# A change to a kernel

A Trainium2 kernel in raw Bass. Each change is traced through the code before it is run; then its result is given, and at the end why.

## The inputs

From the reference program:

~~~python
D_MODEL = 1024
BATCH = 1
SEQ = 512
DEPTH = 1
CONV_W = D_MODEL // 2
N_HEADS = 8
HEAD_DIM = (D_MODEL - CONV_W) // N_HEADS
ATTN_W = N_HEADS * HEAD_DIM
IN_COLS = 3 * CONV_W + 3 * ATTN_W
CONV_K = 3
D_FF = 2816
PLE_DIM = 256
DILATED_PAIRS = ((128, 1), (512, 4), (2048, 16))
BLOCK = 128
EPS = 1e-6
MIX_WIDTH = D_MODEL
A_HEADS = 4
A_DV = MIX_WIDTH // 2 // A_HEADS
A_DK = A_DV // 2
B_HEADS = 4
B_DV = MIX_WIDTH // 2 // B_HEADS
B_DK = B_DV // 2
A_QK = A_HEADS * A_DK
A_V = A_HEADS * A_DV
B_QK = B_HEADS * B_DK
B_V = B_HEADS * B_DV
GLA_RANK = 16
GLA_GATE_TEMP = 16.0
CONV_W_2 = 3
CHUNK = 64
IN_WIDTHS = (2 * A_QK, A_V, A_V, 4 * A_HEADS, B_QK, B_QK, B_V, B_V, 2 * GLA_RANK)
IN_COLS_2 = 2 * A_QK + A_V + A_V + 4 * A_HEADS + B_QK + B_QK + B_V + B_V + 2 * GLA_RANK
_drawn_inputs = setup_inputs
def setup_inputs(seed=0):
    out = dict(first_inputs(seed))
    for name, value in second_inputs(seed + 1).items():
        if name != "x":
            out[name + "_2"] = value
    return out
def setup_inputs(seed=0):
    import zlib
    import numpy as np
    out = dict(_drawn_inputs(seed))
    spreads = {}
    factors = {'conv_b': 7.12,
     'ffn_conv_b': 8.0,
     'g_ple': 6.096,
     'mlstm_conv_b_2': 4.954,
     'mlstm_norm_2': 3.201,
     'gla_b_2': 34.865,
     'ffn_conv_b_2': 6.084,
     'gla_norm_2': 5.644}
    for name, (base, spread) in spreads.items():
        noise = np.random.default_rng([zlib.crc32(name.encode()), seed]).standard_normal(out[name].shape)
        drawn = base * np.exp(spread * noise) if base else spread * noise
        out[name] = __import__('jax').numpy.asarray(drawn.astype(out[name].dtype))
    for name, factor in factors.items():
        out[name] = (out[name] * factor).astype(out[name].dtype)
    return out
~~~

## The kernel

This version passes the check below. Parts that the changes do not touch are left out, as marked.

~~~python
from contextlib import ExitStack
import concourse.bass as bass
from concourse import mybir
F32 = mybir.dt.float32
F32R = mybir.dt.float32r
ALU = mybir.AluOpType
ACT = mybir.ActivationFunctionType
P = 128
T = 512
NT = T // P
D = 1024
DK = D // P
# ... lines 13 to 18 left out
H2 = 4
DV = 128
# ... lines 21 to 37 left out
NPRM = _param_columns()
class Stage:
    def __init__(self, sem, base):
        self.sem = sem
        self.base = base
UNITS = {}
def _unit_table():
# ... lines 45 to 51 stand in the diff
    return at
NU = _unit_table()
DOWN_TILES = (6, 6, 5, 5)
FB = 3
WB = 4
def tokens(j, n=1):
    return slice(j * P, (j + n) * P)
def build(nc, dram, out):
    ctx = ExitStack()
    with ctx:
# ... lines 62 to 70 left out
        KB = 1024
# ... lines 72 to 86 left out
        SQ = put("SQ", [P, 2, T], F32)
        RS = put("RS", [P, T], F32)
        PRM = put("PRM", [P, NPRM], F32)
        CST = put("CST", [P, 3, P], F32)
        COL = put("COL", [P, 256], F32)
        VA_at = base[0]
        VA = put("VA", [P, NT, H2, DV + 1], F32)
        STK = put("STK", [P, T], F32)
        SEL = put("SEL", [P, 8 * P], F32)
        NEG = put("NEG", [P, 2, P], F32)
        assert base[0] <= nc.sbuf_usable_end, (base[0], nc.sbuf_usable_end)
        IDENT, INVD, BONE = (CST[:, i, :] for i in range(3))
# ... lines 99 to 116 left out
        GH = put("GH", [P, DK, T], F32R, S_at)
        GL = put("GL", [P, DK, T], F32R, S_at + 16 * KB)
        R = S_at + 32 * KB
        VB = put("VB", [P, NT, CW], F32, R)
        YB = put("YB", [P, H2, T], F32, R + 8 * KB)
        AO = put("AO", [P, NT, CW], F32, R + 16 * KB)
        KQT = put("KQT", [P, 2, 2, T], F32, R + 24 * KB)
        XG = put("XG", [P, 2, T], F32, R + 32 * KB)
        SAB = put("SAB", [P, 2, 2, T], F32, R + 32 * KB)
# ... lines 126 to 132 left out
        NUM = put("NUM", [P, 2 * NT, DV + 1], F32, A_at + 17 * KB)
        YM = put("YM", [P, H2, T], F32, R + 24 * KB)
        ROWS = put("ROWS", [P, 4, T], F32, VA_at)
        WT = put("WT", [P, 2, 2, T], F32, R + 36 * KB)
# ... lines 137 to 142 stand in the diff
        def prm(name, i=0, rows=slice(0, P)):
            return PRM[rows, PCOLS[name] + i:PCOLS[name] + i + 1]
        def at(t, i, j=0, per=1):
            return t[:, per * i + j, :]
# ... lines 147 to 149 left out
        def ge(eng, s, v, more=0):
            if isinstance(s, Stage):
                s, more = s.sem, more + s.base
            eng.wait_ge(s, v + more)
        def wait(eng, s, i, per, v):
            if per * i + v > 0:
# ... lines 156 to 165 stand in the diff
        ROW = tuple(ROWS[0:8, i, :] for i in range(4))
        MROWS = (PAD[0:8, 1, 0:T], SQ[0:8, 0, :])
        EPS_C, EPS64_C, ONE_C = prm("eps", 0), prm("eps", 1), prm("eps", 2)
# ... lines 169 to 171 left out
        s_used = sem("s_used")
# ... lines 173 to 180 left out
        ALL = ("mix", "ffn", "ple", "mix2", "post", "ffn2", "fpost")
        SPLIT = tuple(n for n in ALL if n not in ("post", "fpost"))
# ... lines 183 to 186 left out
        s_gh, s_gl = stages("gh", SPLIT, DK), stages("gl", SPLIT, DK)
        s_sq, s_acc = stages("sq", ALL, DK), stages("acc", ALL, DK)
        s_ms, s_sd, s_rs = stages("ms", ALL, 1), stages("sd", ALL, 1), stages("rs", ALL, 1)
        s_z, s_zsq, s_hms, s_hsd, s_qk = (sem(f"s_{w}") for w in ("z", "zsq", "hms", "hsd", "qk"))
        s_v, s_rc, s_rcd = sem("s_v"), sem("s_rc"), sem("s_rcd")
# ... lines 192 to 199 left out
            FS["ffn"][w], FS["ffn2"][w] = Stage(s_chunk, 0), Stage(s_chunk, FC)
        s_pin, s_ph, s_pl, s_pgt, s_sg, s_pm, s_ppj, s_pp = (
            sem(f"s_{w}") for w in ("pin", "ph", "pl", "pgt", "sg", "pm", "ppj", "pp"))
# ... lines 203 to 208 stand in the diff
        s_ybr = sem("s_ybr")
        s_y2p = sem("s_y2p")
        STAB = (TMP[:, 2:4, :], STB)
# ... lines 212 to 216 left out
        (s_sel, s_row, s_rw8, s_gabs, s_stk, s_stt, s_cols, s_dup, s_msk, s_gpr, s_lax, s_la, s_xg, s_lm) = (
            sem(f"s_{w}") for w in ("sel", "row", "rw8", "gabs", "stk", "stt", "cols", "dup", "msk", "gpr", "lax",
                                      "la", "xg", "lm"))
        s_vb, s_aof, s_dd, s_ee, s_lv, s_gs, s_gb, s_sad, s_sao, s_go, s_oc, s_ybq = (
            sem(f"s_{w}") for w in ("vb", "aof", "dd", "ee", "lv", "gs", "gb", "sad", "sao", "go", "oc", "ybq"))
        s_apad, s_a1, s_a3, s_aqk, s_br, s_va, s_zero = (
            sem(f"s_{w}") for w in ("apad", "a1", "a3", "aqk", "br", "va", "zero"))
# ... lines 224 to 234 left out
        def _(sp):
            def load_x(k):
                sp.dma_start(X[:, k:k + 2, :], dram["x"][:, k:k + 2, :]).then_inc(s_xin[k // 2], 16)
            load_x(0)
            sp.dma_start(PRM[:], dram["params"]).then_inc(s_prm, 16)
            for u in range(NU):
# ... lines 241 to 243 left out
                sp.dma_start(RAW[:, slot, 0:width], dram["w"][u, :, 0:width]).then_inc(s_raw[slot], 16)
                if u < 3:
                    load_x(2 * u + 2)
                if u == 0:
                    sp.dma_start(CST[:], dram["consts"]).then_inc(s_cst, 16)
                if u == 3:
                    sp.dma_start(BT[:], dram["bias"]).then_inc(s_bt, 16)
# ... lines 251 to 255 left out
        def _(pool):
# ... lines 257 to 286 left out
            def over_rms(n, mix, done, tiles):
                ge(pool, s_rs[n], 1)
                pool.wait_ge(done, DK)
                for m in tiles:
                    nc.gpsimd.tensor_tensor(mix[:, m, :], mix[:, m, :], RS[:], ALU.mult).then_inc(s_mn, 1)
# ... lines 292 to 295 left out
        def _(pe):
# ... lines 297 to 300 left out
            def ready(u):
                pe.wait_ge(s_split, u + 1)
# ... lines 303 to 311 left out
            def col_unit(u, o, hi, lo, each=None):
                return col_tiles(u, range(DK), range(DK), o, hi, lo, each)
# ... lines 314 to 326 left out
            def row_unit(u, n, hi, lo, banks=4, each=None):
                s = u % NS
                if each is not None:
                    ge(pe, each, 2 * n + 2)
                for t in range(NT):
                    for kk in range(2):
                        k = 2 * n + kk
                        c = slice(kk * T, (kk + 1) * T)
                        ins = mm3(pb[banks + t], hi[:, k, tokens(t)], lo[:, k, tokens(t)], WH[:, s, c], WL[:, s, c],
                                  k == 0, k == DK - 1)
                return ins
# ... lines 338 to 362 left out
            for n in range(4):
                u = UNITS["v"][0] + n
                ready(u)
                if n == 0:
                    ge(pe, s_sd["mix"], 1)
                    pe.wait_ge(s_rcd, 1)
                row_unit(u, n, AH, AL).then_inc(s_used, 1)
# ... lines 370 to 435 left out
            for m in range(WB, DK):
                ready(UNITS["wo"][0] + m)
                ge(pe, s_x["ffn"], m - WB + 1)
                col_unit(UNITS["wo"][0] + m, pb[m % WB], YH, YL).then_inc(s_used, 1)
            def ffn(f, norm, down, free):
                S, u0 = FS[f], UNITS[f][0]
                def chunk(c):
                    for w, s in enumerate((S["pad"], S["up"])):
# ... lines 444 to 446 left out
                        col_unit(u, pb[2 * (c % FB) + w], AH, AL).then_inc(s_used, 1)
# ... lines 448 to 455 left out
                def down_tile(m):
                    k0 = 0
# ... lines 458 to 484 left out
            for m in range(DK):
                u = UNITS["pgate"][0] + m
                ready(u)
                if m == 1:
                    pe.wait_ge(s_pp, DK)
# ... lines 490 to 543 stand in the diff
                    kq = level(3 + m) if m < 6 else KQT[:, p, :, :]
                    for u in range(2):
                        c = slice(j * P + u * HD, j * P + (u + 1) * HD)
                        for hh in range(2):
                            r = slice(hh * HD, (hh + 1) * HD)
                            ins = nc.tensor.matmul(PS[u * HD:(u + 1) * HD, hh, m * HD:(m + 1) * HD],
                                                   kq[r, 0, c], kq[r, 1, c], start=True, stop=True)
# ... lines 551 to 553 left out
                for l, c in ((2, tokens(j)), (1, tokens(j ^ 1)), (0, slice(2 * P, T) if j < 2 else slice(0, 2 * P))):
                    kq = level(l)
# ... lines 556 to 560 left out
            def mix_step(n):
# ... lines 562 to 564 left out
                if j == 0:
                    if p:
                        pe.wait_ge(s_va, NT + 1)
                    else:
                        pe.wait_ge(s_aof, NT)
                for hh in range(2):
                    h = 2 * p + hh
                    for i in range(NT):
                        ins = nc.tensor.matmul(PS[:, 6 + hh, tokens(i)], SAB[:, n % 2, hh, tokens(i)],
# ... lines 574 to 591 stand in the diff
                if m >= 2:
                    pe.wait_ge(s_apad, m - 1)
                col_unit(u, pb[4 + m % 2], GH, GL).then_inc(s_used, 1)
            pe.wait_ge(s_apad, 4)
            pe.wait_ge(s_oc, 1)
            for n in range(4):
                u = UNITS["av"][0] + n
                ready(u)
                row_unit(u, n, GH, GL).then_inc(s_used, 1)
# ... lines 601 to 604 left out
            def stabilisers(h):
                if h == 0:
                    pe.wait_ge(s_zero, 32)
# ... lines 608 to 703 left out
            for m in range(WB, DK):
                ready(u0 + m)
                pe.wait_ge(s_mix, m - WB + 1)
                col_unit(u0 + m, pb[m % WB], YH, YL).then_inc(s_used, 1)
# ... lines 708 to 712 left out
        def _(act):
            n_ac = [0]
            def link(ins):
                n_ac[0] += 1
                ins.then_inc(s_ac, 1)
                act.wait_ge(s_ac, n_ac[0])
# ... lines 719 to 726 left out
            def norm_root(n, bank=6):
                ge(act, s_ms[n], 1)
                A(RS[:], pb[bank], ACT.Sqrt, bias=EPS_C).then_inc(s_sd[n].sem, 1)
            act.wait_ge(s_prm, 16)
            for k in range(DK):
                if k % 2 == 0:
                    act.wait_ge(s_xin[k // 2], 16)
                A(AH[:, k, :], X[:, k, :], ACT.Copy, scale=prm("g_mix", k)).then_inc(s_gh["mix"].sem, 1)
                if k >= 2:
                    ge(act, s_acc["mix"], k - 1)
                A(SQ[:, k % 2, :], X[:, k, :], ACT.Square).then_inc(s_sq["mix"].sem, 1)
            norm_root("mix")
            A(RC, pb[7][:, 0:NT], ACT.Sqrt, bias=EPS_C).then_inc(s_rcd, 1)
# ... lines 740 to 757 left out
            for t in range(NT):
                A(V[:, t, :], pb[4 + t], ACT.Copy, scale=RC[:, t:t + 1]).then_inc(s_v, 1)
# ... lines 760 to 768 left out
            def conv_square(j):
# ... lines 770 to 774 left out
                A(SQ[:, j % 2, :], YC[:, j, :], ACT.Square).then_inc(s_ycsq, 1)
# ... lines 776 to 780 left out
            for n in range(steps + 1):
# ... lines 782 to 786 left out
                if n >= 1:
# ... lines 788 to 792 left out
                    A(PT[:, m % 2, 0:w], pb[4 + m % 2][:, 0:w], ACT.Copy).then_inc(s_ptc, 1)
# ... lines 794 to 803 left out
            A(TMP[:, 3, :], pb[0], ACT.Sqrt, bias=EPS_C, scale=float(D) / CW).then_inc(s_ycsd, 1)
            for j in range(CK):
                act.wait_ge(s_yn, j + 1)
                A(YH[:, j, :], SC[:, j % 2, :], ACT.Copy).then_inc(s_ynh, 1)
            act.wait_ge(s_yt, 1)
            act.wait_ge(s_yl, CK)
            for b in range(CK):
                A(YH[:, CK + b, :], pb[4 + b], ACT.Copy, scale=prm("g_oa", b)).then_inc(s_yh, 1)
# ... lines 812 to 815 left out
            def ffn(f, norm, func, down):
                S = FS[f]
                norm_root(norm)
                def chunk(i, j):
# ... lines 820 to 826 left out
                    A(at(SH, i, j, 2), TMP[:, 2 + j, :], ACT.Copy).then_inc(S["sh"].sem, 1)
# ... lines 828 to 831 left out
                if f == "ffn":
                    ge(act, S["sl"], FC)
                    act.dma_start(PIN[:], dram["p"]).then_inc(s_pin, 16)
                    act.wait_ge(s_pin, 16)
                    for q in range(2):
                        A(PH[:, q, :], PIN[:, q, :], ACT.Copy).then_inc(s_ph, 1)
                def tile(i, j):
                    if f == "ffn":
                        norm_tile("ple", "g_ple", i, 2, j, AH)
                    else:
                        wait(act, s_used, i, 8, u0 + 4 * (j + 1))
                        norm_tile("fpost", None, i, 2, j, None, x=pb[4 + j], split=False)
                        A(at(MIX2, i, j, 2), pb[4 + j], ACT.Copy, scale=prm_at("fpost2", 0, i, 2, j)
# ... lines 845 to 848 left out
            for m in range(DK):
                if m % 4 == 3:
                    act.wait_ge(s_used, UNITS["pproj"][0] + m // 4 + 1)
                else:
                    act.wait_ge(s_ppj, m - m // 4 + 1)
# ... lines 854 to 860 stand in the diff
                    A(SG[:, m, :], TMP[:, m % 2, :], ACT.Sigmoid).then_inc(s_sg, 1)
                if m >= 2:
                    norm_tile("mix2", "pre2", (m - 2) // 2, 2, m % 2, GH)
# ... lines 864 to 885 stand in the diff
            link(A(ROW[2], ROW[1], ACT.Abs))
            link(A(ROW[2], ROW[2], ACT.Exp, scale=-1.0))
            def stack_rows():
                act.wait_ge(s_gabs, 2)
                for g, src in enumerate((ROW[2], ROW[1], SQ[rows, 1, :], ACC[rows, :])):
                    ins = A(STK[32 * g:32 * g + 8, :], src, ACT.Copy)
# ... lines 892 to 904 stand in the diff
                g, b = NL * p + l, (BIG + SMALL)[l]
                act.wait_ge(s_dd, g + 1)
                d = DIST[p][l % 2].rearrange("p d (n s w) -> p d n s w", s=2, w=b)
                A(d[:, :, :, 0, :], d[:, :, :, 0, :], ACT.Exp, scale=-1.0 / 16.0)
                A(d[:, :, :, 1, :], d[:, :, :, 1, :], ACT.Exp, scale=1.0 / 16.0).then_inc(s_ee, 1)
            def conv_first_tap(m):
                dst = (AQ if m < 2 else AK)[:, m % 2, :]
                act.wait_ge(s_apad, m + 1)
                A(dst, PAD[:, 0, 0:T], ACT.Identity, bias=prm("mcb", m), scale=prm("mcw", m)).then_inc(s_a1, 1)
# ... lines 914 to 917 left out
            def heads_out(p):
                act.wait_ge(s_go, NT * (p + 1))
                act.wait_ge(s_lv, NL * (p + 1))
                A(YB[:, 2 * p:2 * p + 2, :], PS[:, 6:8, :], ACT.Copy).then_inc(s_oc, 1)
            def far_copied(n):
                act.wait_ge(s_gb, n + 1)
                if n >= 2:
                    act.wait_ge(s_go, n - 1)
                A(SAB[:, n % 2, :, :], PS[:, 2:4, :], ACT.Copy).then_inc(s_sao, 1)
            for l in range(NL):
                decay_step(0, l)
            act.wait_ge(s_used, UNITS["ao"][0] + 4)
# ... lines 930 to 940 stand in the diff
                for m in taps.get(l, ()):
# ... lines 942 to 953 stand in the diff
            def high_gated(heads):
                for m in heads:
                    act.wait_ge(s_yg, m + 1)
                    A(YH[:, H2 + m, :], BR[:, m, :], ACT.Copy).then_inc(s_y2h, 1)
            def high_turned(heads):
                for m in heads:
                    act.wait_ge(s_y2t, H2 + m + 1)
                    A(YH[:, m, :], pb[TBANK[H2 + m]], ACT.Copy, scale=prm("mnorm", m)).then_inc(s_y2h, 1)
            def stabilisers_copied(h):
# ... lines 963 to 967 left out
                for d in range(2):
                    A(STAB[h % 2][:, d, :], pb[d], ACT.Copy).then_inc(s_bcc, 1)
# ... lines 970 to 976 left out
            for n in range(NT * H2 + 1):
                if n < NT * H2:
# ... lines 979 to 981 left out
                    for d in range(2):
# ... lines 983 to 987 left out
                        A(WT[:, n % 2, d, tokens(j)], WT[:, n % 2, d, tokens(j)], ACT.Exp).then_inc(s_w, 1)
# ... lines 989 to 1001 left out
                if n == 3 * H2 + 1:
# ... lines 1003 to 1006 left out
                    A(MSS[:, 0:3 * NT], MSS[:, 0:3 * NT], ACT.Sqrt, bias=EPS_C, scale=1.0 / DV).then_inc(s_gn, 1)
# ... lines 1008 to 1014 left out
            A(MSS[:, 3 * NT:], MSS[:, 3 * NT:], ACT.Sqrt, bias=EPS_C, scale=1.0 / DV).then_inc(s_gn, 1)
            high_turned(range(3, 4))
            for m in range(DK):
                act.wait_ge(s_used, UNITS["wo2"][0] + m + 1)
                norm_tile("post", None, m // 2, 2, m % 2, None, x=pb[m % WB], split=False)
                A(MIX[:, m, :], pb[m % WB], ACT.Copy, scale=prm("post2", m)).then_inc(s_mix, 1)
# ... lines 1021 to 1025 left out
        def _(dve):
            V_ = nc.vector
            n_vc = [0]
            def link(ins):
                n_vc[0] += 1
                ins.then_inc(s_vc, 1)
                dve.wait_ge(s_vc, n_vc[0])
            def low(n, gain, i, per, j, hi, lo):
                wait(dve, s_gh[n], i, per, j + 1)
                V_.scalar_tensor_tensor(at(lo, i, j, per), at(X, i, j, per), prm_at(gain, 0, i, per, j),
                                        at(hi, i, j, per).bitcast(F32), ALU.mult, ALU.subtract
                                        ).then_inc(s_gl[n].sem, 1)
            def add_square(n, i, per, j):
                wait(dve, s_sq[n], i, per, j + 1)
                if i == 0 and j == 0:
                    V_.tensor_copy(ACC[:], SQ[:, 0, :]).then_inc(s_acc[n].sem, 1)
                else:
                    wait(dve, s_acc[n], i, per, j)
                    V_.tensor_tensor(ACC[:], ACC[:], SQ[:, j % 2, :], ALU.add).then_inc(s_acc[n].sem, 1)
            def norm_reciprocal(n, columns=0):
                ge(dve, s_sd[n], 1)
                V_.reciprocal(RS[:], RS[:]).then_inc(s_rs[n].sem, 1)
                ge(dve, s_rs[n], 1)
                if columns:
                    dve.wait_ge(s_rcd, columns)
# ... lines 1051 to 1058 left out
            def normed(u):
# ... lines 1060 to 1062 left out
                V_.scalar_tensor_tensor((QT if u < CK else KT)[:, u % CK, :], TMP[:, u % 2, :],
                                        prm("qg" if u < CK else "kg"), r, ALU.mult, ALU.mult).then_inc(s_qk, 1)
            for u in range(8):
# ... lines 1066 to 1070 left out
                V_.tensor_tensor(TMP[:, u % 2, :], pb[u % 2], RS[:], ALU.mult).then_inc(s_z, 1)
# ... lines 1072 to 1074 left out
            def conv_c(j):
                dve.wait_ge(s_used, uc + 3 * j + 1)
                V_.tensor_tensor(TMP[:, 0, :], pb[(3 * j) % 2], RS[:], ALU.mult).then_inc(s_cuf, 1)
# ... lines 1078 to 1107 left out
            for n in range(steps + 3):
                if n < steps:
# ... lines 1110 to 1114 left out
                    V_.tensor_tensor_reduce(SC[:, n % 2, 0:w], pb[2 + n % 2][:, 0:w], BT[:, h, T - w:T], 1.0, -3e38,
                                            ALU.add, ALU.max, MX[:, n:n + 1]).then_inc(s_sc, 1)
# ... lines 1117 to 1148 left out
            for m in range(DK):
                dve.wait_ge(s_used, UNITS["wo"][0] + m + 1)
                V_.tensor_tensor(X[:, m, :], X[:, m, :], pb[m % WB], ALU.add).then_inc(s_x["ffn"].sem, 1)
# ... lines 1152 to 1156 left out
            def ffn(f, norm, down):
# ... lines 1158 to 1160 left out
                def up(i, j):
                    wait(dve, s_used, i, 4, u0 + 2 * j + 2)
                    wait(dve, S["sl"], i, 2, j - 1)
                    V_.tensor_tensor(TMP[:, 2 + j, :], pb[2 * ((2 * i + j) % FB) + 1], RS[:], ALU.mult).then_inc(S["up"].sem, 1)
                def chunk(i, j):
                    wait(dve, s_used, i, 4, u0 + 2 * j + 1)
                    wait(dve, S["t3"], i, 2, j - 1)
                    V_.tensor_tensor(PAD[:, j, o:o + T], pb[2 * ((2 * i + j) % FB)], RS[:], ALU.mult).then_inc(S["pad"].sem, 1)
# ... lines 1169 to 1173 left out
                    V_.scalar_tensor_tensor(t, PAD[:, j, 1:T + 1], prm_at("fcw" + sfx, FC, i, 2, j), t,
                                            ALU.mult, ALU.add).then_inc(S["ta"].sem, 1)
                    wait(dve, S["ta"], i, 2, j + 1)
                    V_.scalar_tensor_tensor(t, PAD[:, j, 2:T + 2], prm_at("fcw" + sfx, 2 * FC, i, 2, j), t,
                                            ALU.mult, ALU.add).then_inc(S["t3"].sem, 1)
# ... lines 1179 to 1212 left out
            for m in range(DK + 2):
                if m < DK:
# ... lines 1215 to 1217 left out
                    V_.tensor_tensor(TMP[:, m % 2, :], pb[m % 2], RS[:], ALU.mult).then_inc(s_pgt, 1)
                if 1 <= m <= DK:
# ... lines 1220 to 1223 left out
                    V_.tensor_tensor(X[:, n, :], X[:, n, :], SG[:, n, :], ALU.add).then_inc(s_x["mix2"].sem, 1)
                if m >= 2:
                    g4(m - 2)
            link(V_.memset(PAD[:, :, T + 1:T + 2], 0.0))
# ... lines 1228 to 1238 stand in the diff
                LF, IG, B, BRV = ROW[3], ROW[0], SQ[rows, 1, :], ACC[rows, :]
                CF, CB, MF, MB = ROW[2], ROW[1], *MROWS
                link(V_.scalar_tensor_tensor(LF, ROW[1], 0.0, ROW[2], ALU.min, ALU.subtract))
                V_.tensor_tensor_scan(B, LF, LF, 0.0, ALU.add, ALU.min)
                link(V_.tensor_tensor_scan(BRV[:, ::-1], LF[:, ::-1], LF[:, ::-1], 0.0, ALU.add, ALU.min))
                V_.tensor_tensor(CF, IG, B, ALU.subtract)
                link(V_.tensor_tensor(CB, IG, BRV, ALU.subtract))
                V_.tensor_tensor_scan(MF, CF, CF, 0.0, ALU.max, ALU.max)
# ... lines 1247 to 1283 stand in the diff
                b = (BIG + SMALL)[l]
# ... lines 1285 to 1291 stand in the diff
                own = [list(d.ap[0]), [2 * b, T // (2 * b)], [T + b, 2], [1, b]]
# ... lines 1293 to 1299 stand in the diff
                dve.wait_ge(s_used, UNITS["aqk"][0] + m + 1)
                if m:
                    dve.wait_ge(s_a3, m)
                V_.tensor_tensor(PAD[:, 0, 1:T + 1], pb[4 + m % 2], RS[:], ALU.mult).then_inc(s_apad, 1)
# ... lines 1304 to 1306 left out
                link(V_.scalar_tensor_tensor(dst, PAD[:, 0, 1:T + 1], prm("mcw", 4 + m), dst,
                                             ALU.mult, ALU.add))
                V_.scalar_tensor_tensor(dst, PAD[:, 0, 2:T + 2], prm("mcw", 8 + m), dst,
                                        ALU.mult, ALU.add).then_inc(s_a3, 1)
            masked = TMP[:, 0:2, 0:7 * HD]
            def near_summed(n):
                j = n % NT
                dve.wait_ge(s_gs, n + 1)
                V_.tensor_tensor(masked, PS[:, 0:2, 0:7 * HD],
                                 LM.rearrange("p (o m) -> p o m", o=1).to_broadcast([P, 2, 7 * HD]), ALU.mult
                                 ).then_inc(s_msk, 1)
                dve.wait_ge(s_msk, n + 1)
                dve.wait_ge(s_sao, n + 1)
                for u in range(2):
                    r = slice(u * HD, (u + 1) * HD)
                    ins = V_.tensor_reduce(SAB[r, n % 2, :, j * P + u * HD:j * P + (u + 1) * HD],
                                           masked[r].rearrange("p h (m c) -> p h c m", c=HD),
                                           mybir.AxisListType.X, ALU.add)
                ins.then_inc(s_sad, 1)
                dve.wait_ge(s_sad, n + 1)
            distance(0, 0)
            distance(0, 1)
            for l in range(NL):
# ... lines 1330 to 1343 stand in the diff
            for l in range(NL):
                decayed(1, l)
                if l + 2 < NL:
# ... lines 1347 to 1352 stand in the diff
                link(V_.tensor_tensor(scratch, y[:, h, :], y[:, h, :], ALU.mult))
                return V_.tensor_reduce(sums[:, NT * h:NT * h + NT], scratch.rearrange("p (i c) -> p i c", i=NT),
                                        mybir.AxisListType.X, ALU.add)
            def gated(h):
                for i in range(NT):
                    ins = V_.scalar_tensor_tensor(YM[:, h, tokens(i)], YM[:, h, tokens(i)],
                                                  MSS[:, NT * h + i:NT * h + i + 1], AO[:, i, tokens(h)],
# ... lines 1360 to 1370 left out
            dve.wait_ge(s_zero, 32)
            dve.wait_ge(s_go, 2 * NT)
            def exponents(n):
# ... lines 1374 to 1378 left out
                for d in range(2):
                    c = CG[:, j, d, h + H2 * d:h + H2 * d + 1]
                    V_.scalar_tensor_tensor(WT[:, n % 2, d, tokens(j)], STAB[h % 2][:, d, tokens(j)], c, NEG[:, d, :],
                                            ALU.add, ALU.add).then_inc(s_ad, 1)
# ... lines 1383 to 1410 left out
            def gate_read(m):
                dve.wait_ge(s_used, UNITS["br"][0] + m + 1)
                V_.tensor_tensor(BR[:, m, :], pb[7], RS[:], ALU.mult).then_inc(s_brr, 1)
# ... lines 1414 to 1454 left out
            for m in range(DK):
                dve.wait_ge(s_mn, m + 1)
                V_.tensor_tensor(X[:, m, :], X[:, m, :], MIX[:, m, :], ALU.add).then_inc(s_x["ffn2"].sem, 1)
# ... lines 1458 to 1465 left out
            for m in range(DK):
# ... lines 1467 to 1470 left out
                V_.tensor_tensor(X[:, m, :], X[:, m, :], MIX2[:, m, :], ALU.add).then_inc(s_x["fpost"].sem, 1)
def _masks(np):
# ... lines 1473 to 1479 left out
    log = np.where(seen > 0, np.log(np.maximum(seen, 1)), -1e30)
    slopes = 2.0 ** -(8.0 * np.arange(1, H1 + 1) / H1)
    bias = (log[:, None] - slopes[None, :, None] * np.maximum(dist, 0)[:, None]).astype(np.float32)
# ... lines 1483 to 1494 left out
def _column_units(np, w):
    k, c = w.shape
    return w.reshape(k // P, P, c // P, P).transpose(2, 1, 0, 3).reshape(c // P, P, k)
def _row_units(np, w):
    return w.reshape(4, 2, P, T).transpose(0, 2, 1, 3).reshape(4, P, 2 * T)
# ... lines 1500 to 1508 left out
def _layout(np, a):
# ... lines 1510 to 1512 left out
    conv = np.stack([_column_units(np, x) for x in (cc, cx, cb)], axis=1).reshape(12, P, UW)
    gate_up = lambda x, y: np.stack([_column_units(np, x), _column_units(np, y)], axis=1).reshape(2 * FC, P, UW)
    proj = _column_units(np, g("w_ple_proj")).reshape(2, 4, P, 2 * P).transpose(0, 2, 1, 3).reshape(2, P, UW)
    o = np.cumsum([0, 512, 512, 512, 16, 256, 256, 512, 512, 32])
    aqk, av, ao, ag, bq, bk, bv, br, blr = (w2[:, o[i]:o[i + 1]] for i in range(9))
    small = np.zeros((D, P), w2.dtype)
    small[:, 0:4], small[:, 4:8] = ag[:, 0:4], ag[:, 8:12]
    small[:, 32:36], small[:, 36:40] = ag[:, 4:8], ag[:, 12:16]
    small[:, 64:96] = blr
    ubk, ubq, ubv = _column_units(np, bk), _column_units(np, bq), _row_units(np, bv)
# ... lines 1523 to 1529 stand in the diff
    for d in range(2):
        gw[16 * d:16 * d + 16, :, d] = g("gla_w2_2")[d].reshape(16, 2, P)
    prm = np.zeros((P, NPRM), np.float32)
    def put(name, v, rows=slice(0, P)):
        prm[rows, PCOLS[name]:PCOLS[name] + v.shape[1]] = v
# ... lines 1535 to 1552 left out
def kernel(**inputs):
# ... lines 1554 to 1557 left out
    w, gw, prm = _layout(np, a)
    consts, bias, masks, sel, neg = _masks(np)
# ... lines 1560 to 1564 left out
    dram = {k: nc.dram_tensor(f"in_{k}", v.shape, F32, kind="ExternalInput").ap() for k, v in arrays.items()}
# ... lines 1566 to 1570 left out
~~~

## The check

Each version is built for the chip and then run in the instruction-level simulator with its race detector on. The run must end, and the outputs must be finite and agree with the reference within bounds. A version can fail by a data race, a semaphore race, a deadlock, NaN or inf, wrong values, a read of memory that it has not written, or a refusal by the build. The simulator fills memory that was never written with NaN and refuses most reads of bytes that still belong to an earlier tile.

## Change 1, to the kernel above

~~~diff
--- before.py
+++ after.py
@@ -45,7 +45,7 @@
     at = 0
     for name, n in (("qk", 8), ("v", 4), ("conv", 12), ("wo", 8), ("ffn", 2 * FC), ("down", 32),
                     ("pproj", 2), ("pgate", 8),
-                    ("bva", 2), ("small", 1), ("bvb", 2), ("kq0", 2), ("ao", 4), ("kq1", 2), ("aqk", 4), ("av", 4), ("br", 4),
+                    ("bva", 2), ("small", 1), ("k0", 1), ("bvb", 1), ("q0", 1), ("bvc", 1), ("ao", 4), ("kq1", 2), ("aqk", 4), ("av", 4), ("br", 4),
                     ("wo2", 8), ("ffn2", 2 * FC), ("down2", 32)):
         UNITS[name] = (at, n)
         at += n
@@ -137,6 +137,7 @@
         MIX = put("MIX", [P, DK, T], F32, S_at + 32 * KB)
         MIX2 = put("MIX2", [P, DK, T], F32, A_at)
         PS = ctx.enter_context(nc.psum_tensor("PS", [P, 8, T], F32))
+        CUMP = PS[:, 2:4, :]
         pb = [PS[:, i, :] for i in range(8)]
         def sem(name):
             return ctx.enter_context(nc.semaphore(name))
@@ -156,10 +157,8 @@
                 ge(eng, s, per * i + v)
         CG = COL[:, 0:128].rearrange("p (t g r) -> p t g r", t=NT, g=4)
         BSS, MSS, DN, NRM = COL[:, 128:144], COL[:, 144:160], COL[:, 164:172], COL[:, 172:204]
-        CUM = (XG, YB[:, 2:4, :])
         LOGS = (TMP[:, 0:2, :], AQ[:])
         MINS = (TMP[:, 2:4, :], AK[:])
-        GBANK = (2, 3, 0, 1)
         DIST = ((TMP[:, 2:4, :], AO[:, 0:2, :]), (TMP[:, 2:4, :], KQT[:, 0, :, :]))
         def level(l):
             return LVB[:, l, :, :] if l < 2 else LVS[:, l - 2, :, :]
@@ -203,6 +202,7 @@
         s_gr = sem("s_gr")
         s_gx = sem("s_gx")
         s_gm = sem("s_gm")
+        s_kqc, s_xgc = sem("s_kqc"), sem("s_xgc")
         s_brr, s_bsr, s_ym, s_yg = sem("s_brr"), sem("s_bsr"), sem("s_ym"), sem("s_yg")
         s_ysr = sem("s_ysr")
         s_num = sem("s_num")
@@ -490,54 +490,44 @@
                 if m >= 2:
                     pe.wait_ge(s_pgt, m - 1)
                 col_unit(u, pb[m % 2], AH, AL, s_gl["ple"] if m == 0 else None).then_inc(s_used, 1)
-            def key_query_units(pair, bank):
-                for n in range(2):
-                    u = UNITS[f"kq{pair}"][0] + n
-                    ready(u)
-                    col_unit(u, pb[bank + n], GH, GL).then_inc(s_used, 1)
+            def key_query_unit(name, n, bank):
+                u = UNITS[name][0] + n
+                ready(u)
+                col_unit(u, pb[bank], GH, GL).then_inc(s_used, 1)
             def decay_gates(pair):
-                for n in range(2):
-                    h = 2 * pair + n
-                    nc.tensor.matmul(pb[GBANK[h]], SAB[64:96, 1, 1, h * P:(h + 1) * P], SQ[64:96, 0, :],
+                for d in range(2):
+                    h = 2 * pair + d
+                    nc.tensor.matmul(pb[2 + d], SEL[64:96, h * P:(h + 1) * P], SQ[64:96, 0, :],
                                      start=True, stop=True).then_inc(s_gpr, 1)
+            def value_unit(name, n, k, each=None):
+                u = UNITS[name][0] + n
+                ready(u)
+                row_unit(u, k, GH, GL, each=each).then_inc(s_used, 1)
             ge(pe, s_sd["ple"], 1)
             for n in range(2):
-                u = UNITS["bva"][0] + n
-                ready(u)
-                row_unit(u, n, GH, GL, each=s_gl["mix2"]).then_inc(s_used, 1)
+                value_unit("bva", n, n, s_gl["mix2"])
             u = UNITS["small"][0]
             ready(u)
             pe.wait_ge(s_pgt, DK)
-            col_unit(u, pb[0], GH, GL, s_gl["mix2"]).then_inc(s_used, 1)
+            col_unit(u, pb[1], GH, GL, s_gl["mix2"]).then_inc(s_used, 1)
             statistic("mix2", True, bank=2)
-            for n in range(2, 4):
-                u = UNITS["bvb"][0] + n - 2
-                ready(u)
-                row_unit(u, n, GH, GL).then_inc(s_used, 1)
-                if n == 2:
-                    pe.wait_ge(s_row, 1)
-                    pe.wait_ge(s_sel, 16)
-                    ge(pe, s_sd["mix2"], 1)
-                    pe.wait_ge(s_rcd, 2)
-                    decay_gates(0)
-                    decay_gates(1)
-            pe.wait_ge(s_gr, H2)
-            key_query_units(0, 0)
+            key_query_unit("k0", 0, 0)
+            value_unit("bvb", 0, 2)
+            pe.wait_ge(s_row, 1)
+            pe.wait_ge(s_sel, 16)
+            ge(pe, s_sd["mix2"], 1)
+            pe.wait_ge(s_rcd, 2)
+            decay_gates(0)
+            key_query_unit("q0", 0, 1)
+            value_unit("bvc", 0, 3)
             pe.wait_ge(s_vb, NT)
             for n in range(4):
-                u = UNITS["ao"][0] + n
-                ready(u)
-                row_unit(u, n, GH, GL).then_inc(s_used, 1)
-            pe.wait_ge(s_dup, 2)
-            key_query_units(1, 0)
+                value_unit("ao", n, n)
             def level_step(n):
                 p, j = divmod(n, NT)
                 if j == 0:
                     pe.wait_ge(s_lv, NL * (p + 1))
-                if n == 0:
-                    pe.wait_ge(s_dup, 4)
-                if n == NT:
-                    pe.wait_ge(s_cols, 1)
+                    pe.wait_ge(s_kqc, p + 1)
                 if n:
                     pe.wait_ge(s_msk, n)
                 for m in range(7):
@@ -574,18 +564,24 @@
                                                VB[:, j, h * DV:(h + 1) * DV], start=(i == 0 and j == 0),
                                                stop=(i == NT - 1 and j == NT - 1), skip_group_check=True)
                 ins.then_inc(s_go, 1)
+            def turn_stack():
+                pe.wait_ge(s_stk, 1)
+                for t in range(NT):
+                    ins = nc.tensor.transpose(pb[4][:, tokens(t)], STK[:, tokens(t)], IDENT)
+                ins.then_inc(s_stt, 1)
             def level_steps(p):
                 for j in range(NT + 1):
                     if j < NT:
                         level_step(NT * p + j)
                     if j:
                         mix_step(NT * p + j - 1)
+                    if p and j == 1:
+                        turn_stack()
             level_steps(0)
             pe.wait_ge(s_sao, NT)
-            pe.wait_ge(s_stk, 1)
-            for t in range(NT):
-                ins = nc.tensor.transpose(pb[3][:, tokens(t)], STK[:, tokens(t)], IDENT)
-            ins.then_inc(s_stt, 1)
+            decay_gates(1)
+            key_query_unit("kq1", 0, 0)
+            key_query_unit("kq1", 1, 1)
             for m in range(4):
                 u = UNITS["aqk"][0] + m
                 ready(u)
@@ -854,7 +850,7 @@
                 A(PP[:, m, :], pb[PBANK[m % 4]], ACT.Copy).then_inc(s_pp, 1)
                 if m == 3:
                     norm_root("ple")
-                    act.dma_start(SAB[64:96, 1, 1, :], dram["gla_w"]).then_inc(s_sel, 16)
+                    act.dma_start(SEL[64:96, 0:H2 * P], dram["gla_w"]).then_inc(s_sel, 16)
             for m in range(DK + 2):
                 if m < DK:
                     act.wait_ge(s_pgt, m + 1)
@@ -864,22 +860,21 @@
             norm_root("mix2", 2)
             A(RC, pb[3][:, 0:NT], ACT.Sqrt, bias=EPS_C).then_inc(s_rcd, 1)
             act.dma_start(LM[:], dram["masks"]).then_inc(s_lm, 16)
-            act.dma_start(SEL[:], dram["selectors"]).then_inc(s_zero, 16)
+            act.dma_start(SEL[0:8, :], dram["selectors"][0:8, :]).then_inc(s_zero, 16)
             act.dma_start(NEG[:], dram["negmask"]).then_inc(s_zero, 16)
             def gate_abs(g):
                 act.wait_ge(s_gm, g + 1)
-                A(LOGS[g // 2][:, g % 2, :], pb[GBANK[g]], ACT.Abs, bias=prm("glab", g)).then_inc(s_gr, 1)
+                A(LOGS[g // 2][:, g % 2, :], pb[2 + g % 2], ACT.Abs, bias=prm("glab", g)).then_inc(s_gr, 1)
             def gate_exp(p):
                 act.wait_ge(s_gr, 2 * (p + 1))
                 A(LOGS[p], LOGS[p], ACT.Exp, scale=-1.0).then_inc(s_gx, 1)
             def gate_log(p):
                 act.wait_ge(s_gx, p + 1)
                 A(LOGS[p], LOGS[p], ACT.Ln, bias=ONE_C).then_inc(s_lax, 1)
-            for g in range(H2):
-                gate_abs(g)
+            gate_abs(0)
+            gate_abs(1)
             gate_exp(0)
-            gate_exp(1)
-            act.wait_ge(s_row, 1)
+            gate_log(0)
             rows = slice(0, 8)
             A(ROW[0], SQ[rows, 0, :], ACT.Identity, bias=prm("gib", 0, rows)).then_inc(s_gabs, 1)
             link(A(ROW[1], SQ[32:40, 0, :], ACT.Identity, bias=prm("gfb", 0, slice(32, 40))))
@@ -892,13 +887,18 @@
                 ins.then_inc(s_stk, 1)
             def gate_columns():
                 act.wait_ge(s_stt, 1)
-                link(A(CG, pb[3].rearrange("p (t g r) -> p t g r", t=NT, g=4)[:, :, :, 0:8], ACT.Copy))
+                link(A(CG, pb[4].rearrange("p (t g r) -> p t g r", t=NT, g=4)[:, :, :, 0:8], ACT.Copy))
                 A(CG[:, :, 2:4, :], CG[:, :, 2:4, :], ACT.Exp, scale=-1.0).then_inc(s_cols, 1)
-            gate_log(0)
-            gate_log(1)
-            A(ROW[2], ROW[2], ACT.Ln, bias=ONE_C[rows]).then_inc(s_rw8, 1)
+            def keys_copied(p):
+                act.wait_ge(s_dup, 2 * (p + 1))
+                A(KQT[:, p, :, :], PS[:, 0:2, :], ACT.Copy).then_inc(s_kqc, 1)
+            def sums_copied(p):
+                act.wait_ge(s_xg, 2 * (p + 1))
+                A(CUMP, XG[:], ACT.Copy).then_inc(s_xgc, 1)
+            sums_copied(0)
+            keys_copied(0)
             act.wait_ge(s_rc, 2)
-            act.wait_ge(s_used, UNITS["bvb"][0] + 2)
+            act.wait_ge(s_used, UNITS["bvc"][0] + 1)
             for t in range(NT):
                 A(VB[:, t, :], pb[4 + t], ACT.Copy, scale=RC[:, t:t + 1]).then_inc(s_vb, 1)
             def decay_step(p, l):
@@ -930,11 +930,16 @@
             act.wait_ge(s_lv, NL)
             for t in range(NT):
                 A(AO[:, t, :], pb[4 + t], ACT.Sigmoid, scale=RC[:, t:t + 1]).then_inc(s_aof, 1)
-            stack_rows()
             for n in range(NT):
                 far_copied(n)
+            gate_abs(2)
+            gate_abs(3)
+            gate_exp(1)
+            gate_log(1)
+            A(ROW[2], ROW[2], ACT.Ln, bias=ONE_C[rows]).then_inc(s_rw8, 1)
+            sums_copied(1)
             heads_out(0)
-            gate_columns()
+            keys_copied(1)
             taps = {3: (0,), 6: (1,), 8: (2, 3)}
             for l in range(NL):
                 decay_step(1, l)
@@ -942,12 +947,16 @@
                     conv_first_tap(m)
             for m in range(4):
                 conv_gate(m)
+            stack_rows()
+            act.wait_ge(s_stk, 1)
             act.wait_ge(s_used, UNITS["av"][0] + 4)
             for t in range(NT):
                 A(VA[:, t, :, 0:DV], pb[4 + t].rearrange("p (h c) -> p h c", h=H2), ACT.Copy,
                   scale=RC[:, t:t + 1]).then_inc(s_va, 1)
             for n in range(NT, 2 * NT):
                 far_copied(n)
+                if n == NT + 1:
+                    gate_columns()
             heads_out(1)
             act.wait_ge(s_ybq, 1)
             A(BSS, BSS, ACT.Sqrt, bias=EPS_C, scale=1.0 / DV).then_inc(s_gn, 1)
@@ -1228,11 +1237,11 @@
             norm_reciprocal("mix2", 2)
             rows = slice(0, 8)
             dve.wait_ge(s_used, UNITS["small"][0] + 1)
-            V_.tensor_tensor(SQ[:, 0, :], pb[0], RS[:], ALU.mult).then_inc(s_row, 1)
+            V_.tensor_tensor(SQ[:, 0, :], pb[1], RS[:], ALU.mult).then_inc(s_row, 1)
             V_.memset(STK[:], 0.0)
             def gate_low(g):
                 dve.wait_ge(s_gpr, g + 1)
-                V_.tensor_scalar(MINS[g // 2][:, g % 2, :], pb[GBANK[g]], prm("glab", g), 0.0, ALU.add, ALU.min
+                V_.tensor_scalar(MINS[g // 2][:, g % 2, :], pb[2 + g % 2], prm("glab", g), 0.0, ALU.add, ALU.min
                                  ).then_inc(s_gm, 1)
             def gate_rows():
                 dve.wait_ge(s_rw8, 1)
@@ -1247,37 +1256,40 @@
                 link(V_.tensor_tensor_scan(MB[:, ::-1], CB[:, ::-1], CB[:, ::-1], 0.0, ALU.max, ALU.max))
                 V_.tensor_tensor(B, B, MF, ALU.add)
                 V_.tensor_tensor(BRV, BRV, MB, ALU.add).then_inc(s_gabs, 1)
-            def projected(pair, bank):
-                dve.wait_ge(s_used, UNITS[f"kq{pair}"][0] + 1)
-                V_.tensor_tensor(KQT[:, pair, 0, :], pb[bank], RS[:], ALU.mult).then_inc(s_dup, 1)
-                dve.wait_ge(s_used, UNITS[f"kq{pair}"][0] + 2)
-                V_.scalar_tensor_tensor(KQT[:, pair, 1, :], pb[bank + 1], 0.125, RS[:], ALU.mult, ALU.mult
-                                        ).then_inc(s_dup, 1)
+            def key_projected(name, n):
+                dve.wait_ge(s_used, UNITS[name][0] + n + 1)
+                V_.tensor_tensor(pb[0], pb[0], RS[:], ALU.mult).then_inc(s_dup, 1)
+            def query_projected(name, n):
+                dve.wait_ge(s_used, UNITS[name][0] + n + 1)
+                V_.scalar_tensor_tensor(pb[1], pb[1], 0.125, RS[:], ALU.mult, ALU.mult).then_inc(s_dup, 1)
             def cumulated(g):
                 p, d = divmod(g, 2)
                 dve.wait_ge(s_lax, p + 1)
                 dve.wait_ge(s_gm, g + 1)
-                c, low, log = CUM[p][:, d, :], MINS[p][:, d, :], LOGS[p][:, d, :]
+                if p:
+                    dve.wait_ge(s_go, NT)
+                c, low, log = XG[:, d, :], MINS[p][:, d, :], LOGS[p][:, d, :]
                 if d == 0:
                     V_.tensor_tensor_scan(c, low, log, 0.0, ALU.add, ALU.subtract).then_inc(s_xg, 1)
                 else:
                     V_.memset(c[:, 0:1], 0.0)
                     V_.tensor_tensor_scan(c[:, 1:T], low[:, 0:T - 1], log[:, 0:T - 1], 0.0,
                                           ALU.add, ALU.subtract).then_inc(s_xg, 1)
-            for g in range(H2):
-                gate_low(g)
+            key_projected("k0", 0)
+            gate_low(0)
+            gate_low(1)
             cumulated(0)
             cumulated(1)
-            projected(0, 0)
+            query_projected("q0", 0)
             dve.wait_ge(s_lm, 16)
             def distance(p, l):
                 b = (BIG + SMALL)[l]
                 if l == 0:
-                    dve.wait_ge(s_xg, 2 * (p + 1))
+                    dve.wait_ge(s_xgc, p + 1)
                 if l >= 2:
                     dve.wait_ge(s_lv, NL * p + l - 1)
-                x = CUM[p].rearrange("p d (n w) -> p (d n) w", w=2 * b)
-                ref = x[:, :, b - 1:b].to_broadcast([P, T // b, 2 * b])
+                x = XG.rearrange("p d (n w) -> p (d n) w", w=2 * b)
+                ref = CUMP.rearrange("p d (n w) -> p (d n) w", w=2 * b)[:, :, b - 1:b].to_broadcast([P, T // b, 2 * b])
                 V_.tensor_tensor(DIST[p][l % 2].rearrange("p d (n w) -> p (d n) w", w=2 * b), x, ref,
                                  ALU.subtract).then_inc(s_dd, 1)
             def decayed(p, l):
@@ -1285,7 +1297,7 @@
                 g = NL * p + l
                 dve.wait_ge(s_ee, g + 1)
                 if l == 0:
-                    dve.wait_ge(s_dup, 2 * (p + 1))
+                    dve.wait_ge(s_kqc, p + 1)
                     if p:
                         dve.wait_ge(s_gb, NT)
                 d = DIST[p][l % 2]
@@ -1293,7 +1305,7 @@
                 far = [list(d.ap[0]), [2 * b, T // (2 * b)], [b - T, 2], [1, b]]
                 for kq, factor in ((0, bass.AP(d.tensor, d.offset, own)), (1, bass.AP(d.tensor, d.offset + T, far))):
                     ins = V_.tensor_tensor(level(l)[:, kq, :].rearrange("p (n s w) -> p n s w", s=2, w=b),
-                                           KQT[:, p, kq, :].rearrange("p (n s w) -> p n s w", s=2, w=b),
+                                           pb[kq].rearrange("p (n s w) -> p n s w", s=2, w=b),
                                            factor, ALU.mult)
                 ins.then_inc(s_lv, 1)
             def conv_tile(m):
@@ -1330,14 +1342,14 @@
                 decayed(0, l)
                 if l + 2 < NL:
                     distance(0, l + 2)
-            gate_rows()
+            for n in range(NT):
+                near_summed(n)
+            gate_low(2)
+            gate_low(3)
             cumulated(2)
             cumulated(3)
-            projected(1, 0)
-            for n in range(NT):
-                near_summed(n)
-            dve.wait_ge(s_stk, 1)
-            V_.memset(VA[:, :, :, DV:DV + 1], 1.0).then_inc(s_va, 1)
+            key_projected("kq1", 0)
+            query_projected("kq1", 1)
             tiles = {2: (0,), 5: (1,), 8: (2, 3)}
             distance(1, 0)
             distance(1, 1)
@@ -1347,6 +1359,9 @@
                     distance(1, l + 2)
                 for m in tiles.get(l, ()):
                     conv_tile(m)
+            gate_rows()
+            dve.wait_ge(s_stk, 1)
+            V_.memset(VA[:, :, :, DV:DV + 1], 1.0).then_inc(s_va, 1)
             for n in range(NT, 2 * NT):
                 near_summed(n)
             def head_squares(y, h, sums, scratch):
@@ -1523,7 +1538,8 @@
     w = np.concatenate([
         _column_units(np, wq), _column_units(np, wk), _row_units(np, wv), conv, _column_units(np, g("w_out")),
         gate_up(g("w_gate"), g("w_up")), _down_units(np, g("w_down")), proj, _column_units(np, g("w_ple_gate")),
-        ubv[0:2], _column_units(np, small), ubv[2:4], ubk[0:1], ubq[0:1], _row_units(np, ao), ubk[1:2], ubq[1:2],
+        ubv[0:2], _column_units(np, small), ubk[0:1], ubv[2:3], ubq[0:1], ubv[3:4], _row_units(np, ao), ubk[1:2],
+        ubq[1:2],
         _column_units(np, aqk), _row_units(np, av), _column_units(np, br), _column_units(np, g("w_out_2")),
         gate_up(g("ffn_w_gate_2"), g("ffn_w_up_2")), _down_units(np, g("ffn_w_down_2"))], axis=0)
     gw = np.zeros((32, 2, 2, P), w2.dtype)
~~~

### Trace

1. Inventory, in diff order.
- Unit table: bvb and kq0 become k0, bvb, q0, bvc (five one-unit entries with small).
- CUMP names PSUM banks 2-3; CUM and GBANK go.
- s_kqc and s_xgc are new.
- PE: the projection order changes. Gates use banks 2-3 per pair with weights in SEL[64:96], small moves to bank 1, the transposed stack moves to bank 4, and pair 1 moves behind level_steps(0).
- ACT: gla_w goes to SEL[64:96], selectors only to rows 0:8, keys_copied and sums_copied are added, and the gate work is split by pair.
- DVE: in-place projections in banks 0-1, both sums in XG, references read from CUMP, gate_rows after the pair-1 levels.
- Host: weight units reordered.

2. Do unit numbers and weights agree? After bva (2) and small come k0, bvb, q0, bvc, ao, kq1. The host list is ubv[0:2], small, ubk[0:1], ubv[2:3], ubq[0:1], ubv[3:4], ao, ubk[1:2], ubq[1:2]. PE issues bva 0,1, small, k0, bvb, q0, bvc, ao 0-3, kq1 0,1. All three match. value_unit passes k=0,1,2,3, so `k == 0` starts and k=7 ends each bank's group. The interleaved units lie in banks 0-3, so they clear no bits of banks 4-7.

3. Banks 0 and 1 at first use. Small writes bank 1 after `pe.wait_ge(s_pgt, DK)`, and k0 writes bank 0 after the same wait. q0 overwrites bank 1 after `pe.wait_ge(s_row, 1)`, which DVE raises on reading small. Closed.

4. Gates, pair 0. PE waits s_sd and s_rcd 2, so ACT has read the statistics in banks 2-3. gate_low(0), (1) wait s_gpr 1, 2; gate_abs waits s_gm 1, 2, so ACT and DVE never share a bank here. ACT lost its `s_row` wait before reading SQ rows 0:8. It has passed s_gm, raised by DVE after s_gpr, which PE raised after s_row; the chain orders it.

5. sums_copied(0) writes banks 2-3 after s_xg 2. Earlier readers there are gate_abs (s_gr 2 seen in gate_exp(0)) and gate_low (s_gm 2 seen). Merging `p d (n w) -> p (d n) w` gives T//b groups of 2b, for instance 4 groups of 256 at b=128; shapes agree. `pb[kq]` in decayed is likewise the only PSUM input, and the writes into pb[0], pb[1] are fp32.

6. keys_copied(0) reads banks 0-1 after s_dup 2. Could DVE read them at once and collide? decayed waits `s_kqc, p + 1` first; distance reads banks 2-3 only. level_step(0) overwrites bank 0 only after s_lv NL and s_kqc 1. Far products overwrite banks 2-3 after s_lv NL, when every distance has finished.

7. Pair 1 on PE. decay_gates(1) writes banks 2-3 after `s_sao, NT`, so far_copied(3) has read them. kq1 then writes bank 0. Is near_summed(3) finished reading? That read raises s_msk 4, and no printed wait follows level_step(3) for it. mix_step(3) reads the SAB that near_summed(3) completes; its own wait stands in the left-out lines 562-564. The consumer needs that value in unchanged code too, so the printed lines show no hole. SQ[64:96, 0] is still small's output: gate_rows touches rows 0:8 only, and later.

8. XG shares SAB[:, 0]. cumulated(2) waits `s_go, NT`, so mix_step(2)'s reads of slot 0 have ended. far_copied(4) rewrites it after s_gb 5, which follows s_lv 2*NL, after all distance(1, l). AQ and AK hold LOGS[1] and MINS[1] until cumulated(3); conv_first_tap(0) waits s_apad 1, raised later on DVE. Closed.

9. Deadlock trial. ACT: far_copied(3), gate_abs(2) waiting s_gm 3. DVE: near_summed(3), gate_low(2) waiting s_gpr 3. PE: s_sao 4, then decay_gates(1). Next gate_log(1) raises s_lax 2, cumulated raises s_xg 4, sums_copied(1) proceeds, heads_out(0) has s_go 4, and keys_copied(1) gets s_dup 4 from kq1. distance(1,0) gets s_xgc 2. No cycle. In the first stretch, ACT needs s_dup 2 before the VB copies; q0 precedes PE's s_vb wait.

10. Late rows. gate_rows needs s_rw8 1, given before sums_copied(1). ACT stack_rows follows conv_gate(3) and waits s_gabs 2. ROWS overlaps VA, but ACT waits s_stk 1 before copying VA, and DVE waits it before the memset. PE's av units wait s_apad 4 and s_oc 1, both earlier. Then far_copied(4) follows VA, near_summed(4) follows that, and mix_step(4) waits s_va 5. All advance.

11. turn_stack writes bank 4 after mix_step(4), hence after s_va 5, when all VA copies have read banks 4-7. gate_columns runs after far_copied(5), which needs s_gb 6 and s_go 4; PE issues level_step(5) before turn_stack, so no circle. far_copied(6) needs s_go 5, issued before turn_stack. The removed s_cols wait guarded banks 2-3. Now gate_columns precedes heads_out(1) on ACT. `exponents` reads CG together with STAB, copied by ACT later still; the first later PE write of bank 4 lies in left-out lines.

12. SEL. Rows 64:96 receive 512 columns, the same 32 by 512 block as before, and s_sel 16 guards it. Operands at partitions 64:96 match SQ[64:96]. Selectors fill rows 0:8 only; MROWS are rows 0:8, so an eight-row contraction suffices, though the stabiliser matmul is left out. SEL is now written before mix2's norm; SEL has its own sequential allocation, and no printed buffer overlaps it.

13. Weighing: the riskiest new access is kq1's write of bank 0 behind near_summed(3), resting on mix_step(3) following that sum. XG reuse is closed by `dve.wait_ge(s_go, NT)`, and CUMP by s_xgc and s_lv. No printed line shows a fault, so the forecast is a pass, with residual doubt over the left-out stabiliser code and bank 4's next writer.

Verdict before the run: it passes the check (chance of passing: 80 in 100).

### Result

The version passed the check. It also gave the right result on a Trainium2 chip.

## Why change 1 passed

A near version failed with a data race:

~~~text
RaceCondition: Single-core race (core 0)
WRITE(VA_65) without proper synchronization with prior op READ(ROWS_101) which is Activation instruction #341, but this WRITE is only synchronized with Activation instructions through #335.
Prior Instruction I-8882 : ACT Activation out=[dt.float32@STK_66_set+16384:[[512, 8], [1, 512]]] in=[dt.float32@ROWS_101_set+512:[[2048, 8], [1, 512]], 0, 1, 0] func=ActivationFunctionType.Copy 
[cut]
~~~

From that version to this one:

~~~diff
--- before.py
+++ after.py
@@ -949,4 +949,5 @@
                 conv_gate(m)
             stack_rows()
+            act.wait_ge(s_stk, 1)
             act.wait_ge(s_used, UNITS["av"][0] + 4)
             for t in range(NT):
~~~

`ROWS` and `VA` are both placed at `VA_at`, so `VA` writes land on `ROW[1]` and `ROW[2]`. Before the change, `stack_rows()` ran much earlier, and ACT passed `act.wait_ge(s_stt, 1)` in `gate_columns()` before any `VA` copy. PE raises `s_stt` only after `pe.wait_ge(s_stk, 1)`, so that wait ordered the stack reads ahead of the copies.

The change puts `stack_rows()` directly before the `VA` copies and moves `gate_columns()` behind them. The remaining wait, on `s_used` for the `av` units, does not cover the stack: PE issues those units after `s_apad` 4 and `s_oc` 1, both raised earlier, and `turn_stack()` comes later. The added `act.wait_ge(s_stk, 1)` closes the gap. DVE keeps its own `dve.wait_ge(s_stk, 1)` before the memset of `VA`.

The near version lacks only the ACT wait. Its message names a READ of `ROWS_101` at +512 with output at `STK` +16384, which is `ROW[1]` copied to partition 32. The WRITE to `VA_65` was synchronized through Activation #335, not #341. The writer is likely ACT's `VA` copy, since the memset had its wait. The rule, from the message, is that queue order alone does not order these two ACT accesses.

The trace in hindsight. Step 10 decided it: it names the `ROWS` and `VA` overlap and the ACT wait on `s_stk`. It does not show why the `av` wait would not do, and step 13 ranks a different access as riskiest.

Step 11 is false in "guarded banks 2-3": the transposed stack stood in `pb[3]`, so the removed `s_cols` wait guarded bank 3 alone.

Step 7 rested on the left-out lines of `mix_step`, step 11 on an unprinted next writer of bank 4, and step 12 on the left-out stabiliser matmul. The simulator pass shows that its checks found no fault in these three places, and the chip run gave the right result.

To carry over. When a change moves a read of an overlaid buffer close to the write that replaces it, and moves away a wait that covered it indirectly, check that a wait or an explicit drain before the write still covers the read, even on the same engine.
